# A change to a kernel

A Trainium2 kernel in Tile for eight cores. Each change is traced through the code before it is run; then its result is given, and at the end why.

## The inputs

From the reference program:

~~~python
D_MODEL = 2048
BATCH = 1
SEQ = 256
DEPTH = 1
N_MIXERS = 2
N_HEADS = 16
HEAD_DIM = D_MODEL // N_HEADS
MOBA_BLOCK = 256
MOBA_TOPK = 3
Q_CHUNK = 64
CONV_WIDTH = 31
N_GROUPS = 4
EXPERTS_PER_GROUP = 8
TOP_K_EXPERTS = 2
D_EXPERT = D_MODEL // 4
LN_EPS = 1e-5
NEG_INF = -1e30
DEEPNORM_ALPHA = (2.0 * DEPTH) ** 0.25
DEEPNORM_BETA = (8.0 * DEPTH) ** -0.25
N_ATTN_LAYERS = (DEPTH + N_MIXERS - 1) // N_MIXERS
N_CONV_LAYERS = DEPTH // N_MIXERS
kernel_name = "hybrid_moba_conformer_hmoe_deepnorm"
_drawn_inputs = setup_float32
def setup_float32(seed: int = 0) -> dict:
    key = jax.random.key(0)
    ks = jax.random.split(key, 24)
    D, F, G, E = D_MODEL, D_EXPERT, N_GROUPS, EXPERTS_PER_GROUP
    f32 = jnp.float32
    nrm = lambda k, shape, s: jax.random.normal(k, shape, f32) * s
    ones_n = lambda k, shape: 1.0 + 0.02 * jax.random.normal(k, shape, f32)
    qkv_scale = jnp.concatenate([jnp.ones((2 * D,), f32), jnp.full((D,), DEEPNORM_BETA, f32)])
    return {
        "x": jax.random.normal(ks[0], (BATCH, SEQ, D), f32),
        "attn_w_qkv": nrm(ks[1], (N_ATTN_LAYERS, D, 3 * D), D ** -0.5) * qkv_scale,
        "attn_w_o": nrm(ks[2], (N_ATTN_LAYERS, D, D), DEEPNORM_BETA * D ** -0.5),
        "conv_w_pw1": nrm(ks[3], (N_CONV_LAYERS, D, 2 * D), D ** -0.5),
        "conv_b_pw1": nrm(ks[4], (N_CONV_LAYERS, 2 * D), 0.02),
        "conv_w_dw": nrm(ks[5], (N_CONV_LAYERS, CONV_WIDTH, D), CONV_WIDTH ** -0.5),
        "conv_b_dw": nrm(ks[6], (N_CONV_LAYERS, D), 0.02),
        "conv_ln_g": ones_n(ks[7], (N_CONV_LAYERS, D)),
        "conv_ln_b": nrm(ks[8], (N_CONV_LAYERS, D), 0.02),
        "conv_w_pw2": nrm(ks[9], (N_CONV_LAYERS, D, D), DEEPNORM_BETA * D ** -0.5),
        "mix_ln_g": ones_n(ks[10], (DEPTH, D)),
        "mix_ln_b": nrm(ks[11], (DEPTH, D), 0.02),
        "moe_w_grp": nrm(ks[12], (DEPTH, D, G), D ** -0.5),
        "moe_b_grp": nrm(ks[13], (DEPTH, G), 0.01),
        "moe_w_rt": nrm(ks[14], (DEPTH, D, G, E), D ** -0.5),
        "moe_b_rt": nrm(ks[15], (DEPTH, G, E), 0.01),
        "moe_w_gate": nrm(ks[16], (DEPTH, G, E, D, F), D ** -0.5),
        "moe_w_up": nrm(ks[17], (DEPTH, G, E, D, F), D ** -0.5),
        "moe_w_down": nrm(ks[18], (DEPTH, G, E, F, D), DEEPNORM_BETA * F ** -0.5),
        "ffn_ln_g": ones_n(ks[19], (DEPTH, D)),
        "ffn_ln_b": nrm(ks[20], (DEPTH, D), 0.02),
    }
def setup_float32(seed=0):
    import zlib
    import numpy as np
    out = dict(_drawn_inputs(seed))
    spreads = {}
    factors = {'moe_b_grp': 25.932, 'moe_b_rt': 29.125, 'ffn_ln_g': 8.497, 'ffn_ln_b': 8.367}
    for name, (base, spread) in spreads.items():
        noise = np.random.default_rng([zlib.crc32(name.encode()), seed]).standard_normal(out[name].shape)
        drawn = base * np.exp(spread * noise) if base else spread * noise
        out[name] = __import__('jax').numpy.asarray(drawn.astype(out[name].dtype))
    for name, factor in factors.items():
        out[name] = (out[name] * factor).astype(out[name].dtype)
    return out
def setup_inputs():
    return {k: jnp.asarray(v).astype(jnp.bfloat16) for k, v in setup_float32(0).items()}
~~~

## The kernel

This version passes the check below. Parts that the changes do not touch are left out, as marked.

~~~python
import math
import numpy as np
from concourse import bass, mybir
from concourse.libnrt import PhysicalAddress
from concourse.masks import make_identity
from concourse.replica_groups import get_dma_mask_from_physical, logical_to_physical_core_id
BF = mybir.dt.bfloat16
F32 = mybir.dt.float32
ALU = mybir.AluOpType
ACT = mybir.ActivationFunctionType
AX = mybir.AxisListType
P = 128
D = 2048
KC = D // P
NH = 16
HD = 128
FE = 512
NE = 4
CAP = 64
LIM = 64
OVC = 192
OVH = OVC // 2
NBLK = 4
ALPHA = 2.0 ** 0.25
EPS = 1e-5
SCALE = HD ** -0.5
RG = [list(range(8))]
def input_shard_spec():
    return {
        "attn_w_o": (None, "core_a", ("core_b", "hbm")),
        "moe_w_gate": (None, ("core_a", "core_b"), "hbm", None, None),
        "moe_w_up": (None, ("core_a", "core_b"), "hbm", None, None),
        "moe_w_down": (None, ("core_a", "core_b"), "hbm", None, None),
    }
def _table():
    tab = np.zeros((8, P, 16), np.float32)
    for r in range(8):
        tab[r, :, 2] = 16.0 * r
        tab[r, :, 4 + r // 2] = 1.0
        tab[r, :, 8 + r % 2] = 1.0
    return tab
def _key_bias():
    import ml_dtypes
    kb = np.zeros((8, 3, 2, 256), ml_dtypes.bfloat16)
    for r in range(8):
        for h in range(2):
            left = np.float32(2.0 ** (-8.0 * (2 * r + h + 1) / NH)) * np.arange(256, dtype=np.float32)
            for i in range(3):
                kb[r, i, h] = left.astype(ml_dtypes.bfloat16)
                left = left - kb[r, i, h].astype(np.float32)
    return kb.reshape(8, 3, 512)
class Throttle:
    def __init__(self, tc, depth):
        self.tc, self.depth, self.hist = tc, depth, []
    def __call__(self, inst):
        if len(self.hist) >= self.depth:
            self.tc.add_manual_dep(
                inst.ins, self.hist[-self.depth].ins.name,
                mybir.DependencyInfo(mybir.DependencyClass.Sync, mybir.DependencyReason.DATA),
                reason="bounded queue depth",
            )
        self.hist.append(inst)
        return inst
def kernel(tc, ins, outs):
    nc = tc.nc
    KB = 1024
    V, A, G, T, SP = nc.vector, nc.scalar, nc.gpsimd, nc.tensor, nc.sync
# ... lines 68 to 74 left out
    down_d = ins["moe_w_down"][0, 0]
# ... lines 76 to 85 left out
    ):
        thr = Throttle(tc, 3)
        def ptile(shape, dt, name, tag, bufs):
            return ps.tile(shape, dt, name=name, tag=tag, bufs=bufs)
        xs = big.tile([P, 2, D], BF, name="xs", offset=96 * KB)
        wq = big.tile([P, KC, 256], BF, name="wq", offset=104 * KB)
        wk = big.tile([P, KC, 256], BF, name="wk", offset=112 * KB)
        wv = big.tile([P, KC, 256], BF, name="wv", offset=120 * KB)
        xT = big.tile([P, KC, 256], BF, name="xT", offset=128 * KB)
        oT_all = big.tile([P, 2, 4, 256], BF, name="oT_all", offset=136 * KB)
        ysend = big.tile([P, 2, 256], BF, name="ysend", offset=140 * KB)
        yrecv = big.tile([P, 2, 256], BF, name="yrecv", offset=141 * KB)
        wo = big.tile([P, 8, 512], BF, name="wo", offset=144 * KB)
        z_all = big.tile([P, 8, 334], F32, name="z_all", offset=152 * KB)
        zn = big.tile([P, 2, D], BF, name="zn", offset=163 * KB)
        x_v = x.rearrange("(c p) d -> p c d", p=P)
        pct = sm.tile([P, 16], F32, name="pct")
        kb = big.tile([3, 512], BF, name="kb", offset=64 * KB)
        xc = sm.tile([P, 2, 256], BF, name="xc")
        w36l = sm.tile([P, 4, 36], BF, name="w36l")
        gbl = sm.tile([P, 4, 2], BF, name="gbl")
        bcol = sm.tile([36, 1], BF, name="bcol")
        gbc = sm.tile([KC, 2, P], BF, name="gbc")
        lnv = big.tile([NBLK, 4, 512], BF, name="lnv", offset=70 * KB)
        def ld(dst, src):
            return SP.dma_start(out=dst, in_=src)
        def wsrc(base, hh):
            return wqkv[:, bass.ds(sp_pid * 256 + base, 256)].rearrange("(k p) f -> p k f", p=P)[:, 8 * hh:8 * hh + 8, :]
# ... lines 114 to 132 left out
        for i in range(2):
            col = (sp_pid // 4) * 256 if i == 0 else 256 - (sp_pid // 4) * 256
            ld(wo[:, :, 256 * i:256 * i + 256], wo_d[:, bass.ds(col, 256)].rearrange("(h p) f -> p h f", p=P))
        LNV = ("mix_ln_g", "mix_ln_b", "ffn_ln_g", "ffn_ln_b")
        def ld_lnv(i):
            ld(lnv[:, i, :], ins[LNV[i]][0].rearrange("(b c) -> b c", c=512))
        gu = []
        def load_gu(e):
            t_ = big.tile([P, 2, KC, FE], BF, name=f"gu{e}", offset=(0, 32, 64, 96)[e] * KB)
            gu.append(t_)
            for i, w in enumerate((gate_d, up_d)):
                wv_ = w[e].rearrange("(k p) f -> p k f", p=P)
                for q in range(4):
                    if e == 0 and i == 0:
                        ld_lnv(q)
                    thr(SP.dma_start(out=t_[:, i, 4 * q:4 * q + 4, :], in_=wv_[:, 4 * q:4 * q + 4, :]))
        load_gu(0)
        load_gu(1)
        warm = big.tile([P, 256], BF, name="warm", offset=65 * KB)
        V.memset(warm[:], 0.0)
        V.tensor_copy(out=warm[:, 0:1], in_=warm[:, bass.ds(v_pid // 2, 1)])
        identb = sm.tile([P, P], BF, name="identb")
        make_identity(nc, identb[:])
        onesb = sm.tile([P, P], BF, name="onesb")
        G.memset(onesb[:], 1.0)
        cmask = big.tile([P, P], BF, name="cmask", offset=65 * KB + 512)
        G.memset(cmask[:], 0.0)
        G.affine_select(out=cmask[:], in_=cmask[:], compare_op=ALU.is_ge, fill=-1e30, base=0,
                        pattern=[[-1, P]], channel_multiplier=1)
        utri = sm.tile([P, P], BF, name="utri")
        G.affine_select(out=utri[:], in_=onesb[:], compare_op=ALU.is_gt, fill=0.0, base=0,
                        pattern=[[1, P]], channel_multiplier=-1)
        identf = sm.tile([P, P], F32, name="identf")
        make_identity(nc, identf[:])
        iota_s = sm.tile([P, 8, CAP], F32, name="iota_s")
        G.iota(iota_s[:], pattern=[[0, 8], [1, CAP]], base=0, channel_multiplier=0,
               allow_small_or_imprecise_dtypes=True)
        iota_q = sm.tile([P, 16], F32, name="iota_q")
        G.iota(iota_q[:], pattern=[[-1, 16]], base=0, channel_multiplier=1,
               allow_small_or_imprecise_dtypes=True)
        halfc = sm.tile([P, 2], F32, name="halfc")
        G.memset(halfc[:], -0.5)
        I32 = mybir.dt.int32
        dif = big.tile([P, 2, P], I32, name="dif", offset=68 * KB)
        G.iota(dif[:, 0], pattern=[[1, P]], base=P, channel_multiplier=-1)
        V.tensor_scalar(out=dif[:, 1], in0=dif[:, 0], scalar1=15, scalar2=None, op0=ALU.bitwise_and)
        V.tensor_scalar(out=dif[:, 0], in0=dif[:, 0], scalar1=31, scalar2=None, op0=ALU.bitwise_and)
        blk = sm.tile([P, P], F32, name="blk")
        V.tensor_scalar(out=blk[:], in0=dif[:, 0], scalar1=0, scalar2=1.0 / D, op0=ALU.is_equal, op1=ALU.mult)
        sel = sm.tile([P, 2, 32], BF, name="sel")
        V.memset(sel[:], 0.0)
        for c in range(2):
            V.tensor_scalar(out=sel[:, c, :].rearrange("p (q c) -> p q c", c=2)[:, :, c], in0=dif[:, 1, 0:16], scalar1=0, scalar2=None, op0=ALU.is_equal)
        blkrow = sm.tile([NBLK, P], BF, name="blkrow")
        G.affine_select(out=blkrow[:], in_=onesb[0:NBLK, :], compare_op=ALU.is_ge, fill=0.0, base=0,
                        pattern=[[1, P]], channel_multiplier=-32)
        G.affine_select(out=blkrow[:], in_=blkrow[:], compare_op=ALU.is_ge, fill=0.0, base=31,
                        pattern=[[-1, P]], channel_multiplier=32)
        selT = sm.tile([P, 2, 32], BF, name="selT")
        V.memset(selT[:], 0.0)
        for c in range(2):
            V.tensor_scalar(out=selT[:, c, :].rearrange("p (q c) -> p q c", c=2)[:, :, c], in0=iota_q[:], scalar1=pct[:, 2:3], scalar2=None,
                            op0=ALU.is_equal)
        with tc.manual_schedule(engines={mybir.EngineType.PE}):
            pwarm = ptile([P, 256], F32, "pwarm", "sc", 2)
# ... lines 198 to 200 left out
            for c in range(2):
                for hh in range(2):
                    pt = ptile([P, 8, P], BF, f"pt{c}{hh}", "mm" if c else "tp", 4 if c else 2)
                    for k in range(8):
                        T.transpose(out=pt[:, k, :], in_=xs[:, c, (8 * hh + k) * P:(8 * hh + k + 1) * P], identity=identb[:])
                    ev[hh](out=xT[:, 8 * hh:8 * hh + 8, c * P:(c + 1) * P], in_=pt[:])
            qkT = big.tile([P, 4, 256], BF, name="qkT", offset=74 * KB)
            for i, w in enumerate((wq, wk)):
                for h in range(2):
                    pq = ptile([P, 256], F32, f"pq{i}{h}", "mm", 4)
                    for k in range(KC):
                        T.matmul(out=pq[:], lhsT=w[:, k, h * HD:(h + 1) * HD], rhs=xT[:, k, :], start=k == 0, stop=k == KC - 1)
                    if i == 0:
                        A.activation(out=qkT[:, h, :], in_=pq[:], func=ACT.Copy, scale=SCALE)
                    else:
                        V.tensor_copy(out=qkT[:, 2 + h, :], in_=pq[:])
            prs = {}
            for h in range(2):
                for c in range(2):
                    nk = P * (c + 1)
                    psc = ptile([P, 256], F32, f"sc{h}{c}", "mm" if h else "sc", 4 if h else 2)
                    T.matmul(out=psc[:, :nk], lhsT=onesb[0:3, :], rhs=kb[:, 256 * h:256 * h + nk], start=True, stop=False)
                    T.matmul(out=psc[:, P * c:nk], lhsT=identb[:], rhs=cmask[:], start=False, stop=False)
                    T.matmul(out=psc[:, :nk], lhsT=qkT[:, h, c * P:(c + 1) * P], rhs=qkT[:, 2 + h, :nk], start=False, stop=True)
                    nmx = sm.tile([P, 1], F32, name=f"nmx{h}{c}", tag="nmx", bufs=4)
                    V.tensor_reduce(out=nmx[:], in_=psc[:, :nk], axis=AX.X, op=ALU.max, negate=True)
                    pr = big.tile([P, 256], BF, name=f"pr{h}{c}", offset=66 * KB + 512 * (2 * h + c))
                    sme = sm.tile([P, 1], F32, name=f"sme{h}{c}", tag="sme", bufs=4)
                    A.activation(out=pr[:, :nk], in_=psc[:, :nk], func=ACT.Exp, bias=nmx[:], accum_out=sme[:])
                    rc = sm.tile([P, 1], F32, name=f"rc{h}{c}", tag="rc", bufs=4)
                    V.reciprocal(out=rc[:], in_=sme[:])
                    V.tensor_scalar(out=pr[:, :nk], in0=pr[:, :nk], scalar1=rc[:], scalar2=None, op0=ALU.mult)
                    prs[h, c] = pr
            vs = big.tile([P, 2, 256], BF, name="vs", offset=76 * KB)
            oT = big.tile([P, 2, 256], BF, name="oT", offset=77 * KB)
            pTs = []
            for c in range(2):
                pv = ptile([P, 256], F32, f"pv{c}", "mm", 4)
                for k in range(KC):
                    T.matmul(out=pv[:], lhsT=xT[:, k, c * P:(c + 1) * P], rhs=wv[:, k, :], start=k == 0, stop=k == KC - 1)
                ev[c](out=vs[:, c, :], in_=pv[:])
                if c == 1:
                    break
                for h in range(2):
# ... lines 245 to 247 left out
                    pT = big.tile([P, 3, P], BF, name=f"pT{h}", offset=78 * KB + 768 * h)
                    ev[1 - h](out=pT[:], in_=ptp[:])
                    pTs.append(pT)
            for h in range(2):
                po = ptile([P, 2, P], F32, f"po{h}", "mm", 4)
                for i, (qc, kc) in enumerate(((0, 0), (1, 0), (1, 1))):
                    T.matmul(out=po[:, qc, :], lhsT=vs[:, kc, h * HD:(h + 1) * HD], rhs=pTs[h][:, i, :],
                             start=kc == 0, stop=kc == qc)
                ev[h](out=oT[:, h, :], in_=po[:].rearrange("p c t -> p (c t)"))
        xTo = big.tile([P, 2, 256], BF, name="xTo", offset=80 * KB)
        V.tensor_copy(out=xTo[:], in_=xT[:, bass.ds((v_pid % 4) * 4 + (v_pid // 4) * 2, 2), :])
        pay = sm.tile([P, 334], F32, name="pay")
        payf = pay[:, 256:332].rearrange("p (c s) -> p c s", c=2)
        G.memset(pay[:, 332:334], 0.0)
        gb32 = sm.tile([P, 4, 2], F32, name="gb32")
        w36f = sm.tile([P, 4, 36], F32, name="w36f")
        for i in range(2):
            half = bass.ds((v_pid // 4) * 2 if i == 0 else 2 - (v_pid // 4) * 2, 2)
            V.tensor_copy(out=gb32[:, 2 * i:2 * i + 2], in_=gbl[:, half])
            V.tensor_copy(out=w36f[:, 2 * i:2 * i + 2], in_=w36l[:, half])
        gW = sm.tile([P, 4, 36], F32, name="gW")
        for c in range(4):
            V.tensor_scalar(out=gW[:, c, :], in0=w36f[:, c, :], scalar1=gb32[:, c, 0:1], scalar2=None, op0=ALU.mult)
        gbT = sm.tile([P, 2, KC], F32, name="gbT")
        lnb = sm.tile([P, 4, 512], BF, name="lnb")
        load_gu(2)
        load_gu(3)
        zf = sm.tile([P, 2, 256], F32, name="zf")
        def keep_warm(name, src, n):
            pw = ptile([P, 512], F32, name, "sc", 2)
            for _ in range(n):
                T.matmul(out=pw[:], lhsT=src[:, 0:P], rhs=src, start=True, stop=True)
        with (
            tc.collective(replica_groups=RG, shared_outs=[oT_all[:], yrecv[:], z_all[:]], sems=5) as cc,
            tc.manual_schedule(engines={mybir.EngineType.PE}),
        ):
# ... lines 284 to 299 left out
            V.tensor_copy(out=xc[:], in_=pxc[:])
            p36 = ptile([36, 2], F32, "p36", "mm", 4)
            for c in range(2):
                T.matmul(out=p36[:], lhsT=w36f[:, c, :], rhs=gb32[:, c, :], start=c == 0, stop=c == 1)
            V.tensor_copy(out=pay[0:36, 332:333], in_=p36[:, 0:1])
            V.scalar_tensor_tensor(out=pay[0:36, 333:334], in0=bcol[:], scalar=0.125, in1=p36[:, 1:2], op0=ALU.mult, op1=ALU.add)
            pg = ptile([P, 2, KC], BF, "pg", "tp", 2)
            for i in range(2):
                T.transpose(out=pg[:, i, :], in_=gbc[:, i, :], identity=identb[:KC, :KC])
            V.tensor_copy(out=gbT[:], in_=pg[:])
            for i in range(4):
                pl = ptile([P, 512], F32, f"pl{i}", "mm", 4)
                T.matmul(out=pl[:], lhsT=blkrow[:], rhs=lnv[:, i, :], start=True, stop=True)
                A.copy(out=lnb[:, i, :], in_=pl[:])
            keep_warm("pwarm1", lnb[:, 3, :], 10)
            zT = big.tile([P, 4, 256], F32, name="zT", offset=163 * KB)
            yo = big.tile([P, 2, 256], F32, name="yo", offset=167 * KB)
            pys = [ptile([P, 512], F32, f"py{c}", "mm", 4) for c in range(2)]
            for c in range(2):
                for h in range(2):
# ... lines 320 to 322 left out
                A.copy(out=ysend[:, c, :], in_=pys[c][:, 256:512])
                V.scalar_tensor_tensor(out=zf[:, c, :], in0=xc[:, c, :], scalar=ALPHA, in1=pys[c][:, 0:256], op0=ALU.mult, op1=ALU.add)
                A.copy(out=yo[:, c, :], in_=pys[c][:, 256:512])
            for c in range(2):
                pz = ptile([P, 4, P], F32, f"pz{c}", "mm", 4)
                for j in range(4):
                    src = zf[:, c, j * P:(j + 1) * P] if j < 2 else yo[:, c, (j - 2) * P:(j - 1) * P]
                    T.transpose(out=pz[:, j, :], in_=src, identity=identf[:])
                V.tensor_copy(out=zT[:, :, c * P:(c + 1) * P], in_=pz[:])
            for c in range(2):
                plg = ptile([P, 36], F32, f"plg{c}", "mm", 4)
                for j in range(4):
                    T.matmul(out=plg[:], lhsT=zT[:, j, c * P:(c + 1) * P], rhs=gW[:, j, :], start=j == 0, stop=j == 3)
                V.tensor_copy(out=payf[:, c, 0:36], in_=plg[:])
            z1 = sm.tile([P, 2, 256], F32, name="z1")
            sq = sm.tile([P, 2, 256], F32, name="sq")
            for arm in tc.SwitchCoreId([mybir.EngineType.Pool], n=128):
                rank = arm.logical % 8
                dst = logical_to_physical_core_id(arm.logical - rank + (rank + 4) % 8)
                to = PhysicalAddress.from_phys(dst)
                mask = get_dma_mask_from_physical(arm.pa.phys, dst)
                for c in range(2):
                    cc.remote_dma(yrecv[:, c, :], ysend[:, c, :], remote_sem=cc.sems[2 + c], pid=to.pnc,
                                  routing_id=to.rid, dma_engine_mask=mask)
            for c in range(2):
                cc.wait_inc(cc.sems[2 + c], 8, acquire=[yrecv[:, c, :]])
                V.scalar_tensor_tensor(out=z1[:, c, :], in0=yrecv[:, c, :], scalar=1.0, in1=zf[:, c, :], op0=ALU.mult, op1=ALU.add,
                                       accum_out=payf[:, c, 36:37])
                A.activation(out=sq[:, c, :], in_=z1[:, c, :], func=ACT.Square, accum_out=payf[:, c, 37:38])
                V.tensor_copy(out=pay[:, c * 128:(c + 1) * 128].bitcast(BF), in_=z1[:, c, :])
            inc = cc.remote_dma_broadcast_einops(z_all[:], pay[:], remote_sem=cc.sems[4], repeat="R p f -> S p R f")
            cc.wait_inc(cc.sems[4], inc, acquire=[z_all[:]])
            ss = sm.tile([36, 2], F32, name="ss")
            V.tensor_reduce(out=ss[:], in_=z_all[0:36, :, 332:334].rearrange("p r s -> p s r"), axis=AX.X, op=ALU.add)
            SC = ptile([P, 2, 36], F32, "SC", "mm", 4)
            for i in range(2):
                T.matmul(out=SC[:, i, :], lhsT=ss[:, i:i + 1].to_broadcast([36, P]), rhs=identf[0:36, 0:36], start=True, stop=True)
            zw = z_all[:].rearrange("p r f -> p (r f)")[:, 0:256].bitcast(BF)
            keep_warm("pwarm2", zw, 12)
        tot = sm.tile([P, 2, 38], F32, name="tot")
        for c in range(2):
            V.tensor_reduce(out=tot[:, c, :],
                            in_=z_all[:, :, 256 + 38 * c:256 + 38 * (c + 1)].rearrange("p r s -> p s r"),
                            axis=AX.X, op=ALU.add)
        nmu = sm.tile([P, 2], F32, name="nmu")
        V.tensor_scalar(out=nmu[:], in0=tot[:, :, 36], scalar1=-1.0 / D, scalar2=None, op0=ALU.mult)
        nmu2 = sm.tile([P, 2], F32, name="nmu2")
        V.tensor_tensor(out=nmu2[:], in0=nmu[:], in1=nmu[:], op=ALU.mult)
        var = sm.tile([P, 2], F32, name="var")
        V.scalar_tensor_tensor(out=var[:], in0=tot[:, :, 37], scalar=1.0 / D, in1=nmu2[:], op0=ALU.mult, op1=ALU.subtract)
        V.tensor_scalar(out=var[:], in0=var[:], scalar1=0.0, scalar2=EPS, op0=ALU.max, op1=ALU.add)
        rstd = sm.tile([P, 2], F32, name="rstd")
        G.tensor_tensor(out=rstd[:], in0=var[:], in1=halfc[:], op=ALU.pow)
        L = sm.tile([P, 2, 36], F32, name="L")
        for c in range(2):
            V.scalar_tensor_tensor(out=L[:, c, :], in0=SC[:, 0, :], scalar=nmu[:, c:c + 1], in1=tot[:, c, 0:36],
                                   op0=ALU.mult, op1=ALU.add)
        for c in range(2):
            V.scalar_tensor_tensor(out=L[:, c, :], in0=L[:, c, :], scalar=rstd[:, c:c + 1], in1=SC[:, 1, :],
                                   op0=ALU.mult, op1=ALU.add)
        nmr = sm.tile([P, 2], F32, name="nmr")
        G.tensor_tensor(out=nmr[:], in0=nmu[:], in1=rstd[:], op=ALU.mult)
        for c in range(2):
            zo = zn[:, c, :].rearrange("p (k a f) -> p a k f", k=4, a=2)
            zi = z_all[:, :, c * 128:(c + 1) * 128].bitcast(BF).rearrange("p (a k) f -> p a k f", a=2)
            if c == 0:
                A.activation(out=zo, in_=zi, func=ACT.Identity, scale=rstd[:, 0:1], bias=nmr[:, 0:1])
            else:
                G.tensor_scalar(out=zo, in0=zi, scalar1=nmu[:, 1:2], scalar2=rstd[:, 1:2], op0=ALU.add, op1=ALU.mult)
        gm = sm.tile([P, 2], F32, name="gm")
        V.tensor_reduce(out=gm[:], in_=L[:, :, 0:4], axis=AX.X, op=ALU.max)
        e8 = sm.tile([P, 2, 8], F32, name="e8")
        V.tensor_copy(out=e8[:], in_=L[:, :, bass.ds((v_pid // 2) * 8 + 4, 8)])
        own1 = sm.tile([P, 2], F32, name="own1")
        V.tensor_tensor(out=own1[:], in0=L[:, :, bass.ds(v_pid // 2, 1)].rearrange("p c o -> p (c o)"), in1=gm[:], op=ALU.is_ge)
        m8 = sm.tile([P, 2, 8], F32, name="m8")
        for c in range(2):
            V.max(out=m8[:, c, :], in_=e8[:, c, :])
        e4 = sm.tile([P, 2, 4], F32, name="e4")
        V.tensor_copy(out=e4[:], in_=e8[:, :, bass.ds((v_pid % 2) * 4, 4)])
        maskb = sm.tile([P, 2, 4], BF, name="maskb")
        for c in range(2):
            V.tensor_scalar(out=maskb[:, c, :], in0=e4[:, c, :], scalar1=m8[:, c, 1:2], scalar2=own1[:, c:c + 1],
                            op0=ALU.is_ge, op1=ALU.mult)
        ppos = ptile([P, 2, 4], F32, "ppos", "mm", 4)
        T.matmul(out=ppos[:, 0, :], lhsT=utri[:], rhs=maskb[:, 0, :], start=True, stop=True)
        T.matmul(out=ppos[:, 1, :], lhsT=onesb[:], rhs=maskb[:, 0, :], start=True, stop=False)
        T.matmul(out=ppos[:, 1, :], lhsT=utri[:], rhs=maskb[:, 1, :], start=False, stop=True)
        pos = sm.tile([P, 2, 4], F32, name="pos")
        V.tensor_scalar(out=pos[:], in0=maskb[:], scalar1=-1000.0, scalar2=1000.0, op0=ALU.mult, op1=ALU.add)
        V.tensor_tensor(out=pos[:], in0=ppos[:], in1=pos[:], op=ALU.add)
        pov = sm.tile([P, 2, 4], F32, name="pov")
        G.tensor_scalar(out=pov[:], in0=pos[:], scalar1=-float(LIM), scalar2=None, op0=ALU.add)
        if LIM < CAP:
            far = sm.tile([P, 2, 4], F32, name="far")
            V.tensor_scalar(out=far[:], in0=pos[:], scalar1=float(LIM), scalar2=1000.0, op0=ALU.is_ge, op1=ALU.mult)
            V.tensor_tensor(out=pos[:], in0=pos[:], in1=far[:], op=ALU.add)
        Pm = sm.tile([P, 2, NE * CAP], BF, name="Pm")
        for c in range(2):
            V.tensor_tensor(out=Pm[:, c, :].rearrange("p (e s) -> p e s", e=NE), in0=iota_s[:, 0:4],
                            in1=pos[:, c, :].unsqueeze(2).to_broadcast([P, 4, CAP]), op=ALU.is_equal)
        xgT = big.tile([P, KC, NE * CAP], BF, name="xgT", offset=128 * KB)
        for k in range(KC):
            px = ptile([P, NE * CAP], F32, f"px{k}", "mm", 4)
            for c in range(2):
                T.matmul(out=px[:], lhsT=zn[:, c, k * P:(k + 1) * P], rhs=Pm[:, c, :], start=c == 0, stop=c == 1)
            if k % 2 == 0:
                V.tensor_scalar(out=xgT[:, k, :], in0=px[:], scalar1=gbT[:, 0, k:k + 1], scalar2=gbT[:, 1, k:k + 1],
                                op0=ALU.mult, op1=ALU.add)
            else:
                A.activation(out=xgT[:, k, :], in_=px[:], func=ACT.Identity, scale=gbT[:, 0, k:k + 1], bias=gbT[:, 1, k:k + 1])
        y_ov = big.tile([P, 2, D], BF, name="y_ov", offset=152 * KB)
        gsh = sm.tile([P, 2, 4], F32, name="gsh")
        V.tensor_tensor(out=gsh[:], in0=L[:, :, 0:4], in1=gm[:].unsqueeze(2).to_broadcast([P, 2, 4]), op=ALU.subtract)
        A.activation(out=gsh[:], in_=gsh[:], func=ACT.Exp)
        gs = sm.tile([P, 2], F32, name="gs")
        V.tensor_reduce(out=gs[:], in_=gsh[:], axis=AX.X, op=ALU.add)
        d8 = sm.tile([P, 2, 2], F32, name="d8")
        V.tensor_tensor(out=d8[:], in0=m8[:, :, 0:2], in1=m8[:, :, 0:1].to_broadcast([P, 2, 2]), op=ALU.subtract)
        A.activation(out=d8[:], in_=d8[:], func=ACT.Exp)
        es = sm.tile([P, 2], F32, name="es")
        V.tensor_reduce(out=es[:], in_=d8[:], axis=AX.X, op=ALU.add)
        V.tensor_tensor(out=es[:], in0=es[:], in1=gs[:], op=ALU.mult)
        V.reciprocal(out=es[:], in_=es[:])
        ex4 = sm.tile([P, 2, 4], F32, name="ex4")
        V.tensor_tensor(out=ex4[:], in0=e4[:], in1=m8[:, :, 0:1].to_broadcast([P, 2, 4]), op=ALU.subtract)
        A.activation(out=ex4[:], in_=ex4[:], func=ACT.Exp)
        comb = sm.tile([P, 2, 4], F32, name="comb")
        for c in range(2):
            V.scalar_tensor_tensor(out=comb[:, c, :], in0=ex4[:, c, :], scalar=es[:, c:c + 1], in1=maskb[:, c, :],
                                   op0=ALU.mult, op1=ALU.mult)
        Pc = sm.tile([P, 2, NE * CAP], BF, name="Pc")
        G.tensor_tensor(out=Pc[:].rearrange("p c (e s) -> p (c e) s", e=NE),
                        in0=Pm[:].rearrange("p c (e s) -> p (c e) s", e=NE),
                        in1=comb[:].rearrange("p c e -> p (c e)").unsqueeze(2).to_broadcast([P, 8, CAP]), op=ALU.mult)
        G.memset(y_ov[:], 0.0)
        pcnt = ptile([P, 4], F32, "pcnt", "mm", 4)
        for c in range(2):
            T.matmul(out=pcnt[:], lhsT=onesb[:], rhs=maskb[:, c, :], start=c == 0, stop=c == 1)
        cntm = sm.tile([P, 1], F32, name="cntm")
        V.tensor_reduce(out=cntm[:], in_=pcnt[:], axis=AX.X, op=ALU.max)
        cnti = sm.tile([P, 1], mybir.dt.int32, name="cnti")
        V.tensor_copy(out=cnti[:], in_=cntm[:])
        PT = sm.tile([P, 2, 256], BF, name="PT")
        for pr_ in range(2):
            pp = ptile([P, 2, P], BF, f"pp{pr_}", "tp", 2)
            for c in range(2):
                T.transpose(out=pp[:, c, :], in_=Pc[:, c, pr_ * P:(pr_ + 1) * P], identity=identb[:])
            V.tensor_copy(out=PT[:, pr_, :], in_=pp[:].rearrange("p c t -> p (c t)"))
        pres = ptile([P, 512], F32, "pres", "mm", 4)
        for b in range(NBLK):
            for c in range(2):
                T.matmul(out=pres[32 * b:32 * b + 32, :], lhsT=selT[:, c, :], rhs=zn[:, c, 512 * b:512 * b + 512],
                         start=c == 0, stop=c == 1, tile_position=(0, 32 * b))
        ax = sm.tile([P, 512], F32, name="ax")
        V.scalar_tensor_tensor(out=ax[:], in0=pres[:], scalar=ALPHA, in1=lnb[:, 0, :], op0=ALU.mult, op1=ALU.mult)
        V.scalar_tensor_tensor(out=ax[:], in0=lnb[:, 1, :], scalar=ALPHA, in1=ax[:], op0=ALU.mult, op1=ALU.add)
        def overflow():
            cv = nc.values_load(cnti[0:1, 0:1], min_val=0, max_val=256)
            with tc.If(cv > LIM):
                B0 = 136 * KB
                iov = big.tile([P, OVC], BF, name="iov", offset=B0 + 15 * KB + 512)
                G.iota(iov[:], pattern=[[1, OVC]], base=0, channel_multiplier=0, allow_small_or_imprecise_dtypes=True)
                with tc.For_i(0, NE, 1) as e:
                    pc_e = sm.tile([P, 2, 2], F32, name="pc_e")
                    V.tensor_copy(out=pc_e[:, 0, :], in_=pov[:, :, bass.ds(e, 1)].rearrange("p c o -> p (c o)"))
                    V.tensor_copy(out=pc_e[:, 1, :], in_=comb[:, :, bass.ds(e, 1)].rearrange("p c o -> p (c o)"))
                    Pov = big.tile([P, 2, 192], BF, name="Pov", offset=160 * KB)
                    Pco = big.tile([P, 2, 192], BF, name="Pco", offset=160 * KB + 768)
                    for c in range(2):
                        V.tensor_scalar(out=Pov[:, c, :OVC], in0=iov[:], scalar1=pc_e[:, 0, c:c + 1], scalar2=None, op0=ALU.is_equal)
                        V.tensor_scalar(out=Pco[:, c, :OVC], in0=Pov[:, c, :OVC], scalar1=pc_e[:, 1, c:c + 1], scalar2=None, op0=ALU.mult)
                    xgo = big.tile([P, KC, OVC], BF, name=f"xgo", offset=B0)
                    for k in range(KC):
                        px = ptile([P, OVC], F32, f"pxo{k}", "mm", 4)
                        for c in range(2):
                            T.matmul(out=px[:], lhsT=zn[:, c, k * P:(k + 1) * P], rhs=Pov[:, c, :OVC], start=c == 0, stop=c == 1)
                        V.tensor_scalar(out=xgo[:, k, :], in0=px[:], scalar1=gbT[:, 0, k:k + 1], scalar2=gbT[:, 1, k:k + 1],
                                        op0=ALU.mult, op1=ALU.add)
                    PTo = big.tile([OVH, 2, 256], BF, name=f"PTo", offset=161 * KB + 512)
                    for s2 in range(2):
                        ppo = ptile([OVH, 2, P], BF, f"ppo{s2}", "tp", 2)
                        for c in range(2):
                            T.transpose(out=ppo[:, c, :], in_=Pco[:, c, OVH * s2:OVH * s2 + OVH], identity=identb[:])
                        V.tensor_copy(out=PTo[:, s2, :], in_=ppo[:].rearrange("p c t -> p (c t)"))
                    hov = big.tile([P, 4, OVC], BF, name=f"hov", offset=B0 + 14 * KB)
                    for j in range(4):
                        gj = big.tile([P, 2, KC, P], BF, name=f"gj{j}", offset=B0 + 6 * KB)
                        pj = []
                        for i, w in enumerate((gate_d, up_d)):
                            G.dma_start(out=gj[:, i], in_=w[bass.ds(e, 1)][:, :, j * P:(j + 1) * P].rearrange("o (k p) f -> p (o k) f", p=P))
                            pg_ = ptile([P, OVC], F32, f"pgo{j}{i}", "mm", 4)
                            for k in range(KC):
                                T.matmul(out=pg_[:], lhsT=gj[:, i, k, :], rhs=xgo[:, k, :], start=k == 0, stop=k == KC - 1)
                            pj.append(pg_)
                        A.activation(out=hov[:, j, :], in_=pj[0][:], func=ACT.Silu)
                        V.tensor_tensor(out=hov[:, j, :], in0=hov[:, j, :], in1=pj[1][:], op=ALU.mult)
                    for b in range(NBLK):
                        db = big.tile([P, 4, 512], BF, name=f"db{b}", offset=B0 + 6 * KB)
                        G.dma_start(out=db[:], in_=down_d[bass.ds(e, 1)][:, :, 512 * b:512 * b + 512].rearrange("o (j p) d -> p (o j) d", p=P))
                        yo = big.tile([OVH, 2, 512], BF, name=f"yo{b}", offset=B0 + 10 * KB)
                        for s2 in range(2):
                            pyo = ptile([OVH, 512], F32, f"pyo{b}{s2}", "mm", 4)
                            for j in range(4):
                                T.matmul(out=pyo[:], lhsT=hov[:, j, OVH * s2:OVH * s2 + OVH], rhs=db[:, j, :], start=j == 0, stop=j == 3)
                            V.tensor_copy(out=yo[:, s2, :], in_=pyo[:])
                        for c in range(2):
                            pto = ptile([P, 512], F32, f"pto{b}{c}", "mm", 4)
                            for s2 in range(2):
                                T.matmul(out=pto[:], lhsT=PTo[:, s2, c * P:(c + 1) * P], rhs=yo[:, s2, :], start=s2 == 0, stop=s2 == 1)
                            yv = y_ov[:, c, 512 * b:512 * b + 512]
                            V.tensor_tensor(out=yv, in0=yv, in1=pto[:], op=ALU.add)
        hT = []
        for e in range(NE):
            if e == NE - 1:
                overflow()
            h_ = sm.tile([P, 4, CAP], BF, name=f"hT{e}")
            hT.append(h_)
            pgu = []
            for i in range(2):
                pp = ptile([P, 4, CAP], F32, f"pgu{e}{i}", "mm", 4)
                pgu.append(pp)
                for j in range(4):
                    for k in range(KC):
                        T.matmul(out=pp[:, j, :], lhsT=gu[e][:, i, k, j * P:(j + 1) * P],
                                 rhs=xgT[:, k, e * CAP:(e + 1) * CAP], start=k == 0, stop=k == KC - 1)
            sg = sm.tile([P, 4, CAP], F32, name=f"sg{e}", tag="sg", bufs=2)
            A.activation(out=sg[:], in_=pgu[0][:], func=ACT.Silu)
            V.tensor_tensor(out=h_[:], in0=sg[:], in1=pgu[1][:], op=ALU.mult)
        PARTS = ((0, 0, 512), (1, 0, 512), (2, 0, 512), (3, 0, 256), (3, 256, 256))
        NP = len(PARTS)
        recv = [big.tile([P, 2, w], BF, name=f"recv{n}", offset=(136 + 2 * b) * KB + 4 * c0)
                for n, (b, c0, w) in enumerate(PARTS)]
        every = big.tile([P, 2, 8, 256], BF, name="every", offset=144 * KB)
        G.memset(every[:], 0.0)
        z2 = big.tile([P, 512], F32, name="z2", offset=167 * KB)
        st2 = sm.tile([P, 4], F32, name="st2")
        G.memset(st2[:, 0:3], 0.0)
        G.memset(st2[:, 3:4], EPS * D / 3)
        ob = sm.tile([P, 512], BF, name="ob")
        with (
            tc.collective(replica_groups=RG, shared_outs=[r[:] for r in recv] + [every[:]], sems=NP + 2) as cc,
            tc.manual_schedule(engines={mybir.EngineType.PE, mybir.EngineType.DVE, mybir.EngineType.Activation}),
        ):
            incs, dws = {}, []
            for n, (b, c0, w) in enumerate(PARTS):
                dw = big.tile([P, NE, 4, w], BF, name=f"dw{n}", offset=16 * b * KB + 32 * c0)
# ... lines 570 to 572 left out
                for e in range(0, NE, step):
                    src = down_d[e:e + step][:, :, col:col + w].rearrange("e (j p) d -> p (e j) d", p=P)
                    thr(SP.dma_start(out=dw[:, e:e + step].rearrange("p e j d -> p (e j) d"), in_=src))
            prs2 = {}
# ... lines 577 to 581 left out
            ysbs = [big.tile([P, 2, w], BF, name=f"ysb{n}", offset=(128 + 2 * (n % 2)) * KB) for n, (b, c0, w) in enumerate(PARTS)]
            pts = {}
            def down(n, pr_):
                b, c0, w = PARTS[n]
                pyd = ptile([P, w], F32, f"pyd{n}{pr_}", "mm", 4)
                for j in range(4):
                    for i in range(2):
                        e = 2 * pr_ + i
                        T.matmul(out=pyd[64 * i:64 * i + 64, :], lhsT=hT[e][:, j, :], rhs=dws[n][:, e, j, :],
                                 start=j == 0, stop=j == 3, tile_position=(0, 64 * i))
                ev[1 - pr_](out=ysbs[n][:, pr_, :], in_=pyd[:])
            def base(n):
                b, c0, w = PARTS[n]
                for c in range(2):
                    pts[n, c] = ptile([P, w], F32, f"pt_{n}{c}", "sc", 2)
                    T.matmul(out=pts[n, c][:], lhsT=identb[:], rhs=y_ov[:, c, 512 * b + c0:512 * b + c0 + w], start=True, stop=False)
            def comb_(n, pr_):
                for c in range(2):
                    T.matmul(out=pts[n, c][:], lhsT=PT[:, pr_, c * P:(c + 1) * P], rhs=ysbs[n][:, pr_, :],
                             start=False, stop=pr_ == 1)
            def send(n):
                b, c0, w = PARTS[n]
                ys = big.tile([P, 2, w], BF, name=f"ys{n}", offset=(132 + 2 * (n % 2)) * KB)
                for c in range(2):
                    ev[c](out=ys[:, c, :], in_=pts[n, c][:])
                incs[n] = cc.remote_dma_broadcast_einops(recv[n][:], ys[:], remote_sem=cc.sems[n],
                                                         rearrange="R (S q) c d -> S (R q) c d", sizes={"q": 16})
            def reduce(n):
                b, c0, w = PARTS[n]
                cc.wait_inc(cc.sems[n], incs[n], acquire=[recv[n][:]])
                early = n == NP - 1
                prs_ = [prs2[0], prs2[1]] if early else [ptile([P, w], F32, f"pr2{n}", "mm", 4)]
                for pr2 in prs_:
                    for c in range(2):
# ... lines 616 to 621 left out
                sq2 = big.tile([P, 512], F32, name=f"sq2{n}", offset=(163 + 2 * (n % 2)) * KB)
                if early:
                    V.tensor_scalar(out=zr, in0=pr2[rows, :], scalar1=1.0, scalar2=0.0, op0=ALU.mult, op1=ALU.add,
                                    accum_out=st2[rows, k:k + 1])
                    A.activation(out=sq2[rows, 0:w], in_=prs_[1][rows, :], func=ACT.Square, accum_out=st2[rows, k + 1:k + 2])
                else:
                    V.scalar_tensor_tensor(out=zr, in0=pr2[rows, :], scalar=1.0, in1=ax[rows, c0:c0 + w], op0=ALU.mult,
                                           op1=ALU.add, accum_out=st2[rows, k:k + 1])
                    A.activation(out=sq2[rows, 0:w], in_=zr, func=ACT.Square, accum_out=st2[rows, k + 1:k + 2])
            def contribute(n):
                down(n, 0)
                down(n, 1)
                base(n)
                comb_(n, 0)
                comb_(n, 1)
                send(n)
# ... lines 638 to 656 left out
            reduce(4)
            pst = ptile([P, 2], F32, "pst", "mm", 4)
            T.matmul(out=pst[:], lhsT=blk[:], rhs=st2[:, 0:2], start=True, stop=False)
            T.matmul(out=pst[:], lhsT=blk[:], rhs=st2[:, 2:4], start=False, stop=True)
            m2 = sm.tile([P, 1], F32, name="m2")
            V.tensor_scalar(out=m2[:], in0=pst[:, 0:1], scalar1=pst[:, 0:1], scalar2=None, op0=ALU.mult)
            var2 = sm.tile([P, 1], F32, name="var2")
            V.tensor_scalar(out=var2[:], in0=pst[:, 1:2], scalar1=m2[:], scalar2=EPS, op0=ALU.subtract, op1=ALU.max)
            rstd2 = sm.tile([P, 1], F32, name="rstd2")
# ... lines 666 to 670 left out
            for cols in halves:
                V.scalar_tensor_tensor(out=ob[:, cols], in0=z2[:, cols], scalar=rstd2[:], in1=lnb[:, 3, cols],
                                       op0=ALU.mult, op1=ALU.add)
            for arm in tc.SwitchCoreId([mybir.EngineType.Pool], n=128):
                rank = arm.logical % 8
# ... lines 676 to 687 left out
            for i in range(2):
                for b in range(NBLK):
                    SP.dma_start(out=ov[i, b], in_=every[32 * b:32 * b + 32, i, :, :])
~~~

## The check

Each version is built for the chip and then run in the instruction-level simulator with its race detector on. The run must end, and the outputs must be finite and agree with the reference within bounds. A version can fail by a data race, a semaphore race, a deadlock, NaN or inf, wrong values, a read of memory that it has not written, or a refusal by the build. The simulator fills memory that was never written with NaN and refuses most reads of bytes that still belong to an earlier tile. Tile gives a tile its slot at its first write; tiles of one tag take their slots in the order in which the code first writes them, while other ready work may be reordered; a deadlock over slots is found when the kernel is built.

## Change 1, to the kernel above

~~~diff
--- before.py
+++ after.py
@@ -358,7 +358,7 @@
             for i in range(2):
                 T.matmul(out=SC[:, i, :], lhsT=ss[:, i:i + 1].to_broadcast([36, P]), rhs=identf[0:36, 0:36], start=True, stop=True)
             zw = z_all[:].rearrange("p r f -> p (r f)")[:, 0:256].bitcast(BF)
-            keep_warm("pwarm2", zw, 12)
+            keep_warm("pwarm2", zw, 8)
         tot = sm.tile([P, 2, 38], F32, name="tot")
         for c in range(2):
             V.tensor_reduce(out=tot[:, c, :],
@@ -483,54 +483,59 @@
                 B0 = 136 * KB
                 iov = big.tile([P, OVC], BF, name="iov", offset=B0 + 15 * KB + 512)
                 G.iota(iov[:], pattern=[[1, OVC]], base=0, channel_multiplier=0, allow_small_or_imprecise_dtypes=True)
+                znk = big.tile([P, 2, P], BF, name="znk", offset=161 * KB + 512)
+                gbk = sm.tile([P, 2], F32, name="gbk")
+                Pov = big.tile([P, 2, OVC], BF, name="Pov", offset=160 * KB)
+                Pco = big.tile([P, 2, OVC], BF, name="Pco", offset=160 * KB + 768)
+                xgo = big.tile([P, KC, OVC], BF, name="xgo", offset=B0)
+                PTo = big.tile([OVH, 2, 256], BF, name="PTo", offset=162 * KB)
+                hov = big.tile([P, 4, OVC], BF, name="hov", offset=B0 + 14 * KB)
+                gj = big.tile([P, 2, KC, P], BF, name="gj", offset=B0 + 6 * KB)
+                db = big.tile([P, 4, 512], BF, name="db", offset=B0 + 6 * KB)
+                yov = big.tile([OVH, 2, 512], BF, name="yov", offset=B0 + 10 * KB)
+                pc_e = sm.tile([P, 2, 2], F32, name="pc_e")
                 with tc.For_i(0, NE, 1) as e:
-                    pc_e = sm.tile([P, 2, 2], F32, name="pc_e")
                     V.tensor_copy(out=pc_e[:, 0, :], in_=pov[:, :, bass.ds(e, 1)].rearrange("p c o -> p (c o)"))
                     V.tensor_copy(out=pc_e[:, 1, :], in_=comb[:, :, bass.ds(e, 1)].rearrange("p c o -> p (c o)"))
-                    Pov = big.tile([P, 2, 192], BF, name="Pov", offset=160 * KB)
-                    Pco = big.tile([P, 2, 192], BF, name="Pco", offset=160 * KB + 768)
                     for c in range(2):
-                        V.tensor_scalar(out=Pov[:, c, :OVC], in0=iov[:], scalar1=pc_e[:, 0, c:c + 1], scalar2=None, op0=ALU.is_equal)
-                        V.tensor_scalar(out=Pco[:, c, :OVC], in0=Pov[:, c, :OVC], scalar1=pc_e[:, 1, c:c + 1], scalar2=None, op0=ALU.mult)
-                    xgo = big.tile([P, KC, OVC], BF, name=f"xgo", offset=B0)
-                    for k in range(KC):
-                        px = ptile([P, OVC], F32, f"pxo{k}", "mm", 4)
-                        for c in range(2):
-                            T.matmul(out=px[:], lhsT=zn[:, c, k * P:(k + 1) * P], rhs=Pov[:, c, :OVC], start=c == 0, stop=c == 1)
-                        V.tensor_scalar(out=xgo[:, k, :], in0=px[:], scalar1=gbT[:, 0, k:k + 1], scalar2=gbT[:, 1, k:k + 1],
-                                        op0=ALU.mult, op1=ALU.add)
-                    PTo = big.tile([OVH, 2, 256], BF, name=f"PTo", offset=161 * KB + 512)
+                        V.tensor_scalar(out=Pov[:, c, :], in0=iov[:], scalar1=pc_e[:, 0, c:c + 1], scalar2=None, op0=ALU.is_equal)
+                        V.tensor_scalar(out=Pco[:, c, :], in0=Pov[:, c, :], scalar1=pc_e[:, 1, c:c + 1], scalar2=None, op0=ALU.mult)
                     for s2 in range(2):
                         ppo = ptile([OVH, 2, P], BF, f"ppo{s2}", "tp", 2)
                         for c in range(2):
                             T.transpose(out=ppo[:, c, :], in_=Pco[:, c, OVH * s2:OVH * s2 + OVH], identity=identb[:])
                         V.tensor_copy(out=PTo[:, s2, :], in_=ppo[:].rearrange("p c t -> p (c t)"))
-                    hov = big.tile([P, 4, OVC], BF, name=f"hov", offset=B0 + 14 * KB)
-                    for j in range(4):
-                        gj = big.tile([P, 2, KC, P], BF, name=f"gj{j}", offset=B0 + 6 * KB)
+                    with tc.For_i(0, KC, 1) as k:
+                        V.tensor_copy(out=znk[:], in_=zn[:, :, bass.ds(k * P, P)])
+                        V.tensor_copy(out=gbk[:], in_=gbT[:, :, bass.ds(k, 1)].rearrange("p i o -> p (i o)"))
+                        px = ptile([P, OVC], F32, "pxo", "mm", 4)
+                        for c in range(2):
+                            T.matmul(out=px[:], lhsT=znk[:, c, :], rhs=Pov[:, c, :], start=c == 0, stop=c == 1)
+                        V.tensor_scalar(out=xgo[:, bass.ds(k, 1), :].rearrange("p o s -> p (o s)"), in0=px[:], scalar1=gbk[:, 0:1],
+                                        scalar2=gbk[:, 1:2], op0=ALU.mult, op1=ALU.add)
+                    with tc.For_i(0, 4, 1) as j:
                         pj = []
                         for i, w in enumerate((gate_d, up_d)):
-                            G.dma_start(out=gj[:, i], in_=w[bass.ds(e, 1)][:, :, j * P:(j + 1) * P].rearrange("o (k p) f -> p (o k) f", p=P))
-                            pg_ = ptile([P, OVC], F32, f"pgo{j}{i}", "mm", 4)
+                            G.dma_start(out=gj[:, i], in_=w[bass.ds(e, 1)][:, :, bass.ds(j * P, P)].rearrange("o (k p) f -> p (o k) f", p=P))
+                            pg_ = ptile([P, OVC], F32, f"pgo{i}", "mm", 4)
                             for k in range(KC):
                                 T.matmul(out=pg_[:], lhsT=gj[:, i, k, :], rhs=xgo[:, k, :], start=k == 0, stop=k == KC - 1)
                             pj.append(pg_)
-                        A.activation(out=hov[:, j, :], in_=pj[0][:], func=ACT.Silu)
-                        V.tensor_tensor(out=hov[:, j, :], in0=hov[:, j, :], in1=pj[1][:], op=ALU.mult)
-                    for b in range(NBLK):
-                        db = big.tile([P, 4, 512], BF, name=f"db{b}", offset=B0 + 6 * KB)
-                        G.dma_start(out=db[:], in_=down_d[bass.ds(e, 1)][:, :, 512 * b:512 * b + 512].rearrange("o (j p) d -> p (o j) d", p=P))
-                        yo = big.tile([OVH, 2, 512], BF, name=f"yo{b}", offset=B0 + 10 * KB)
+                        hj = big.tile([P, OVC], BF, name="hj", offset=163 * KB - 512)
+                        A.activation(out=hj[:], in_=pj[0][:], func=ACT.Silu)
+                        V.tensor_tensor(out=hov[:, bass.ds(j, 1), :].rearrange("p o s -> p (o s)"), in0=hj[:], in1=pj[1][:], op=ALU.mult)
+                    with tc.For_i(0, NBLK, 1) as b:
+                        G.dma_start(out=db[:], in_=down_d[bass.ds(e, 1)][:, :, bass.ds(b * 512, 512)].rearrange("o (j p) d -> p (o j) d", p=P))
                         for s2 in range(2):
-                            pyo = ptile([OVH, 512], F32, f"pyo{b}{s2}", "mm", 4)
+                            pyo = ptile([OVH, 512], F32, f"pyo{s2}", "mm", 4)
                             for j in range(4):
                                 T.matmul(out=pyo[:], lhsT=hov[:, j, OVH * s2:OVH * s2 + OVH], rhs=db[:, j, :], start=j == 0, stop=j == 3)
-                            V.tensor_copy(out=yo[:, s2, :], in_=pyo[:])
+                            V.tensor_copy(out=yov[:, s2, :], in_=pyo[:])
                         for c in range(2):
-                            pto = ptile([P, 512], F32, f"pto{b}{c}", "mm", 4)
+                            pto = ptile([P, 512], F32, f"pto{c}", "mm", 4)
                             for s2 in range(2):
-                                T.matmul(out=pto[:], lhsT=PTo[:, s2, c * P:(c + 1) * P], rhs=yo[:, s2, :], start=s2 == 0, stop=s2 == 1)
-                            yv = y_ov[:, c, 512 * b:512 * b + 512]
+                                T.matmul(out=pto[:], lhsT=PTo[:, s2, c * P:(c + 1) * P], rhs=yov[:, s2, :], start=s2 == 0, stop=s2 == 1)
+                            yv = y_ov[:, c, bass.ds(b * 512, 512)]
                             V.tensor_tensor(out=yv, in0=yv, in1=pto[:], op=ALU.add)
         hT = []
         for e in range(NE):
~~~

### Trace

1. Hunks in order.
- `keep_warm("pwarm2", zw, 8)`: 12 matmuls become 8 into one PSUM tile of tag "sc".
- Before `tc.For_i(0, NE, 1) as e`, the tiles `znk`, `gbk`, `Pov`, `Pco`, `xgo`, `PTo`, `hov`, `gj`, `db`, `yov` and `pc_e` are now created; most were created inside that loop. `PTo` moves from 161.5 KB to 162 KB. `znk` and `gbk` are new.
- The transposes into `PTo` now come before the `xgo` work.
- The k loop becomes `tc.For_i(0, KC, 1)` and stages `znk` and `gbk`.
- The j loop becomes `tc.For_i(0, 4, 1)`, with a new tile `hj` created inside it at `163 * KB - 512`.
- The b loop becomes `tc.For_i(0, NBLK, 1)`, with one `db` and one `yov`, and a dynamic slice of `y_ov`.

2. `keep_warm`. Each matmul has `start=True, stop=True` into `pw`, and the printed code reads no result from `pw`. With 8 instead of 12, the first is still a clearing write, and `zw` is still read after the acquire of `z_all`. Only PE time changes, so this hunk alters no value.

3. Byte map of the overflow area, per partition, with B0 = 136 KB = 139264.
- `xgo`: 16·192·2 = 6144, so 139264..145408.
- `gj`: 2·16·128·2 = 8192, so 145408..153600.
- `db`: 4·512·2 = 4096, so 145408..149504.
- `yov`: 2·512·2 = 2048 at 146 KB, so 149504..151552.
- `hov`: 4·192·2 = 1536 at 150 KB, so 153600..155136.
- `iov`: 384 at 155136, so up to 155520.
- `y_ov`: 152 KB..160 KB.
- `Pov`: 768 at 163840, so up to 164608.
- `Pco`: 768, so 164608..165376.
- `znk`: 2·128·2 = 512 at 161.5 KB = 165376, so up to 165888.
- `PTo`: 2·256·2 = 1024 at 162 KB = 165888, so up to 166912.
- `hj`: 192·2 = 384 at 163·1024 − 512 = 166400, so up to 166784.
- `zn` begins at 166912.
Two overlaps stand out: `hj` lies inside `PTo`, and `db` and `yov` lie inside `gj`.

4. Do the earlier owners of this area finish in time? `z_all` covers 152 KB plus 8·334·4 = 10688 bytes, 155648..166336, so `znk` and the low part of `PTo` reuse its bytes. Its printed readers are the reductions, `zw` and the two `zn` writes, all before `y_ov`, which already reuses part of the bytes of `z_all`. `overflow()` is called later, at e = 3 of the `hT` loop. The end of `hj` at 166784 stays 128 bytes below `zn`. No live outside tile is struck.

5. The k loop. On trip 0 `znk` takes `zn[:, :, bass.ds(0, 128)]`, on trip 7 columns 896..1023, on trip 15 columns 1920..2047. `gbk` takes `gbT[:, :, k]`: column 0 is the scale and column 1 the shift, as the old scalars `gbT[:, 0, k]` and `gbT[:, 1, k]` were. The matmul has K = 128, M = 128, N = 192, which is 768 fp32 bytes, within a 2 KiB bank. `xgo[:, bass.ds(k, 1), :]` is filled row by row, all 16 rows before the j loop. The scalars are [P, 1] fp32 in SBUF, with one PSUM tensor input. Values and operand forms hold.

6. The j loop's values. `bass.ds(j * P, P)` gives columns 0..127, 128..255, and 384..511 on the last trip, covering FE = 512. The inner `for k in range(KC)` is a Python loop, so the For_i register `k` is not used there. `pgo0` and `pgo1` use two of four "mm" slots; each group opens with `start=k == 0` in its own tile. ScalarE writes `hj`; VectorE multiplies it by `pj[1]` into `hov[:, j]`. The arithmetic is the old one with a staging tile.

7. Can `hj` occupy 166400..166784? Writer of the older tile: `V.tensor_copy(out=PTo[:, s2, :], ...)`, with s2 = 0 at 165888..166400 and s2 = 1 at 166400..166912, partitions 0..95. Reader: `lhsT=PTo[:, s2, c * P:(c + 1) * P]` in the b loop, after the j loop. `hj` covers columns 0..191 of `PTo[:, 1, :]`.
On trip e = 0, `PTo` is first written before the j loop and so owns the bytes. `A.activation(out=hj[:], ...)` on j = 0 is the first write of `hj`, and it needs those bytes. `PTo` is released only after all of its accessors, and the matmuls of the b loop are among them.

8. Is there an order that satisfies both? The write of `hj` waits for the release of `PTo`. That release waits for the `pto` matmuls. Those matmuls read `yov`, which comes from `pyo`, which reads `hov`. `hov[:, j]` is written from `hj`. The chain closes on itself: `hj` → `hov` → `pyo` → `yov` → `pto` → release of `PTo` → `hj`. Reordering ready work does not help, because `PTo` is first written before `hj`, the links from `hj` to `pto` are data dependencies, and the last link is the wait of `hj` for the release of `PTo`. It is a cycle over slots, and such a cycle is found when the kernel is built, whether or not `cv > LIM` holds at run time.

9. The second overlap, `gj` with `db` and `yov`. In the old text the tiles `gj0..gj3`, `db0..db3` and `yo0..yo3` were created inside the e loop, each new one following the last readers of the one before. Now all three are created once, outside the loop. On e = 0 `gj` is read through j = 3, then `db` is written over 145408..149504 and `yov` over 149504..151552. On e = 1 the same `gj` tile is written by DMA again, so its accessors over the whole loop lie on both sides of those of `db`. If its release stands after the e loop, `db` waits for an event behind itself, a second cycle. If it stands after the textual last reader, this cycle does not arise. The exact placement of that release is not printed. The finding of step 8 does not depend on it, since `PTo` is read after `hj` within a single trip.

10. The b loop. `bass.ds(b * 512, 512)` covers 0..2047 in four trips. `pyo` and `pto` are 512 fp32, one bank each. The add into `y_ov` has one PSUM and one SBUF input. `PTo` and `yov` both start at partition 0, with 96 rows. Legal and complete, apart from the overlap of `hj` with `PTo`.

11. Were the ownership order ignored, `PTo[:, 1, 0:192]` would hold SiLU outputs when `pto` reads it. That would be another tile's data, and wrong values whenever some expert has more than 64 tokens. A pass would need the branch never taken as well as no ownership check.

12. Weighing. The k loop, operand shapes and PSUM use hold. Certain on every schedule is the overlap of `hj` with a `PTo` that is still to be read; the `gj`/`db`/`yov` hoist is a further likely cycle. The build meets the slot cycle before any simulation, so the forecast is a deadlock, with a refused read of another tile's bytes as the second possibility.

Verdict before the run: it deadlocks (chance of passing: 4 in 100).

### Result

The version deadlocked.

~~~text
concourse.bass_interp.DeadlockException: Deadlock detected!
Tile hj_2588 (needed by I-2540, BassTileLoopBlock from kernel.py::516) is waiting for a slot of tag 'offset=166400 bytes=384 bufs=1 align_bytes=32' of pool 'big' (bufs=1); live tiles on the bytes of that tag's free slots: PTo_2490.
If tiles on the same bytes must be live at the same time, give one of them other bytes, for example with offset= or a larger ring window.
Core 0, ins I-2591, BassTileLoopBlock from kernel.py::527 deadlocked waiting for instruction I-2590, InstTensorTensor from kernel.py::526 to complete in instruction I-2591
Core 0, ins I-2591, BassTileLoopBlock from kernel.py::527 deadlocked waiting for instruction I-2541, BassTileBranchHintPlaceholder from kernel.py::516 to start in instruction I-2591
Core 0, ins I-2591, BassTileLoopBlock from kernel.py::527 deadlocked waiting for instruction I-2552, InstDMACopy from kernel.py::519 to start in instruction I-2591
Core 0, ins I-2591, BassTileLoopBlock from kernel.py::527 deadlocked waiting for instruction I-2543, BassTileBranchHintPlaceholder from kernel.py::516 to start in instruction I-2591
Core 0, ins I-2591, BassTileLoopBlock from kernel.py::527 deadlocked waiting for instruction I-2570, InstDMACopy from kernel.py::519 to start in instruction I-2591
Core 0, ins I-2591, BassTileLoopBlock from kernel.py::527 deadlocked waiting for instruction I-2572, InstMatmult from kernel.py::522 to start in instruction I-2591
Core 0, ins I-3487, BassTi
~~~

## Trying a fix

Steps 7 and 8 already found this fault: `hj`, 384 bytes at 166400, waits for live `PTo`, which the loop after it still reads. Free bytes beside `iov` number only 128, so another pool must supply `hj`. Step 9's `gj`, `db` and `yov` need lifetimes within one trip of `e`.

~~~diff
--- before.py
+++ after.py
@@ -491,7 +491,4 @@
                 PTo = big.tile([OVH, 2, 256], BF, name="PTo", offset=162 * KB)
                 hov = big.tile([P, 4, OVC], BF, name="hov", offset=B0 + 14 * KB)
-                gj = big.tile([P, 2, KC, P], BF, name="gj", offset=B0 + 6 * KB)
-                db = big.tile([P, 4, 512], BF, name="db", offset=B0 + 6 * KB)
-                yov = big.tile([OVH, 2, 512], BF, name="yov", offset=B0 + 10 * KB)
                 pc_e = sm.tile([P, 2, 2], F32, name="pc_e")
                 with tc.For_i(0, NE, 1) as e:
@@ -514,4 +511,5 @@
                         V.tensor_scalar(out=xgo[:, bass.ds(k, 1), :].rearrange("p o s -> p (o s)"), in0=px[:], scalar1=gbk[:, 0:1],
                                         scalar2=gbk[:, 1:2], op0=ALU.mult, op1=ALU.add)
+                    gj = big.tile([P, 2, KC, P], BF, name="gj", offset=B0 + 6 * KB)
                     with tc.For_i(0, 4, 1) as j:
                         pj = []
@@ -522,7 +520,9 @@
                                 T.matmul(out=pg_[:], lhsT=gj[:, i, k, :], rhs=xgo[:, k, :], start=k == 0, stop=k == KC - 1)
                             pj.append(pg_)
-                        hj = big.tile([P, OVC], BF, name="hj", offset=163 * KB - 512)
+                        hj = sm.tile([P, OVC], BF, name="hj", tag="sg", bufs=2)
                         A.activation(out=hj[:], in_=pj[0][:], func=ACT.Silu)
                         V.tensor_tensor(out=hov[:, bass.ds(j, 1), :].rearrange("p o s -> p (o s)"), in0=hj[:], in1=pj[1][:], op=ALU.mult)
+                    db = big.tile([P, 4, 512], BF, name="db", offset=B0 + 6 * KB)
+                    yov = big.tile([OVH, 2, 512], BF, name="yov", offset=B0 + 10 * KB)
                     with tc.For_i(0, NBLK, 1) as b:
                         G.dma_start(out=db[:], in_=down_d[bass.ds(e, 1)][:, :, bass.ds(b * 512, 512)].rearrange("o (j p) d -> p (o j) d", p=P))
~~~

`hj` takes a slot of tag "sg", whose two 1024-byte slots hold 384 bytes without more space; earlier `sg` tiles end in their own multiplies, so no link leads back to `PTo`. `gj` can end after the j loop before `db` and `yov` are written, once per trip of `e`. The risk is a slot taken inside nested loops, or a fault in the new dynamic slices that the deadlock hid. A pass is likely. Chance of passing: 80 in 100.

The patched version passed the check.

With `hj` off the bytes of `PTo` the reported slot wait is gone and the build completes; the same patch also moved `gj`, `db` and `yov`. The patched version was not run on a chip. It cures the fault and keeps the loops, giving up only the hoist of `gj`, `db` and `yov`. "need lifetimes within one trip" is step 9's guess, unproven. "another pool must supply `hj`" is false: the old code wrote Silu straight into `hov[:, j, :]`.

## Why change 1 failed

Tiles placed by offset that overlap keep the program order of their first writes, and each waits for the last use of the tile written earlier on its bytes. That rule is settled from Tile's source. It cannot be met when that last use needs the waiting tile's own data. Before the change, Silu went straight into `hov[:, j, :]`, so no staging tile claimed bytes of `PTo`.

On a chip. The build stops while the instructions are being ordered, so no program exists and nothing reaches a chip.

The trace in hindsight. Steps 7 and 8 decided it, and step 7's "`PTo` is released only after all of its accessors" held. Step 9's doubt, "a second cycle" between `gj` and `db`/`yov`, is not settled by the message, which names no such pair. Step 12's "further likely cycle" rests on the same guess at the unprinted placement of a release and is not borne out by any message. Step 11's outcome, reached only if ownership were ignored, was not run.

To carry over. When a change adds a tile at a fixed offset, compare its byte range with that of every tile first written earlier and still used later. If one of those later uses needs data that comes from the new tile, an overlap is a slot cycle.
